# A change to a kernel

A Trainium2 kernel in Tile. Each change is traced through the code before it is run; then its result is given, and at the end why.

## The inputs

From the reference program:

~~~python
D_MODEL = 1024
BATCH = 1
SEQ = 512
DEPTH = 2
D_FF = 2816
N_SUB = 3
W_A = D_MODEL // 2
W_B = D_MODEL // 2
H_A = 8
DH_A = W_A // H_A
G_B = 8
DG_B = W_B // G_B
CONV_A = 4
CONV_B = 31
LRU_C = 8.0
W_C = D_MODEL
H_C = 8
DH_C = W_C // H_C
CHUNK = 128
EPS = 1e-6
kernel_name = "hybrid_rglru_conformer_gmlp_block"
_first_inputs = setup_inputs
_narrow_inputs = setup_inputs
~~~

The reference program's inputs, by name, type and shape:

~~~text
x: float32 [1, 512, 1024]
c: float32 [1, 1024]
ada_w: float32 [2, 1024, 9216]
ada_b: float32 [2, 9216]
norm_pre: float32 [2, 3, 1024]
norm_post: float32 [2, 3, 1024]
ffn_w13: float32 [2, 2, 1024, 5632]
ffn_w2: float32 [2, 2, 2816, 1024]
ab_w_in: float32 [1, 1024, 2048]
a_conv_w: float32 [1, 4, 512]
a_conv_b: float32 [1, 512]
a_gate_w: float32 [1, 8, 64, 128]
a_gate_b: float32 [1, 8, 128]
a_lam: float32 [1, 512]
b_conv_w: float32 [1, 31, 512]
b_conv_b: float32 [1, 512]
b_norm_g: float32 [1, 512]
b_norm_b: float32 [1, 512]
ab_w_out: float32 [1, 1024, 1024]
c_w_in: float32 [1, 1024, 2048]
c_b_in: float32 [1, 2048]
c_norm_g: float32 [1, 1024]
c_norm_b: float32 [1, 1024]
c_w_s: float32 [1, 8, 128, 128]
c_b_s: float32 [1, 8, 128]
c_w_out: float32 [1, 1024, 1024]
~~~

## The kernel

This version passes the check below. Parts that the changes do not touch are left out, as marked.

~~~python
from contextlib import ExitStack
import concourse.bass as bass
import concourse.tile as tile
from concourse import mybir
from concourse._compat import with_exitstack
F32 = mybir.dt.float32
F32R = mybir.dt.float32r
I32 = mybir.dt.int32
AF = mybir.ActivationFunctionType
ALU = mybir.AluOpType
ADD, SUB, MUL, MAX, MIN = ALU.add, ALU.subtract, ALU.mult, ALU.max, ALU.min
P = 128
D = 1024
T = 512
KT = D // P
CHUNKS = ((0, 7), (7, 14), (14, 22))
NPAIR = 22
EPS = 1e-6
NTAIL, MTAIL = 7, 7
NPART = 2
TMP, TMPH, CP = 4, 6, 2
NPE, NPOOL = 8, 11
ORDER = "v t0 g x0 t1 x1 s0 t2 x2 s1 t3 x3 s2 a0 s3 a1 a2 a3"
MANS = "PAVG"
AHEAD = 2
W_POOL, W_TAP = 1.404, 0.9
W_N = (0.5, 4.0, 0.2, 1.2, 0.3, 2.0, 0.3)
W_S = (5.02, 32.4)
GSQ = {2, 3}
HLAG = 2
HOLD = 1
LATE, LATE_Y = 3, 1
W_0, W_A, W_ST, W_BC, W_UP, W_SQ, W_H = 1.606, 0.51, 1.903, 0.459, 0.81, 2.2, 0.868
W_SQ1 = 0.8
WARM = (3, 8, 7, 10)
SPREAD = (1, 3)
NGRP = 7
LATEBG = 5
SKIP = 4
GEND = (0, 2, 4)
RS_K, RS_M, RS_LAM = 1595932672.0, 0.7968772241196176, 1.7184540125001495
RS_B = (-0.909977446949489, 0.8672014441568064, -0.9214060018510342, 1.468497630945705)
HALVES = ((0, 256), (256, 512))
MODS = {0: ((1, (1, 0, 2)), (2, (1, 0))), 2: ((2, (2,)), (3, (1, 0, 2))), 3: ((4, (1, 0, 2)), (5, (1, 0))), 5: ((5, (2,)),)}
KEEP = {0: (1, 2), 2: (3,), 3: (4, 5)}
def merge(*lists):
    return [x for _, _, x in sorted(((i + 0.5) / len(v), n, x) for n, v in enumerate(lists) for i, x in enumerate(v))]
_VEC = [
# ... lines 49 to 51 left out
_OFF = {}
# ... lines 53 to 56 left out
NVEC = _n
@with_exitstack
def trunk_kernel(ctx: ExitStack, tc: tile.TileContext, a: dict, out: bass.AP):
    nc = tc.nc
    V, S, PE, G = nc.vector, nc.scalar, nc.tensor, nc.gpsimd
    cst = ctx.enter_context(tc.tile_pool(name="cst", bufs=1))
    sb = ctx.enter_context(tc.tile_pool(name="sb", bufs=1))
    ps = ctx.enter_context(tc.tile_pool(name="ps", bufs=1, space=bass.MemoryType.PSUM))
    dram = ctx.enter_context(tc.tile_pool(name="dram", bufs=1, space=bass.MemoryType.DRAM))
    uid = [0]
    def nm(base):
        uid[0] += 1
        return f"{base}_{uid[0]}"
    def t_tmp(w=T):
        if w == 256:
            return sb.tile([P, w], F32, tag="tmph", bufs=TMPH, name=nm("tmph"))
        return sb.tile([P, w], F32, tag="tmp", bufs=TMP, name=nm("tmp"))
    def t_small(w):
        return sb.tile([P, w], F32, tag=f"small{w}", bufs=6, name=nm("sm"))
    def t_hid(dt=F32):
        return sb.tile([P, T], dt, tag="hid", bufs=16, name=nm("hid"))
    def t_y():
        return sb.tile([P, T], F32, tag="y", bufs=8, name=nm("y"))
    def t_raw():
        return sb.tile([P, 1024], F32, tag="raw", bufs=4, name=nm("raw"))
    def t_mm(shape=(P, T)):
        return ps.tile(list(shape), F32, tag="mm", bufs=6, name=nm("mm"))
    def t_st():
        return ps.tile([P, T], F32, tag="st", bufs=2, name=nm("st"))
    xs = [cst.tile([P, T], F32, name=f"x{f}") for f in range(KT)]
    crow = t_raw()
    nc.sync.dma_start(crow[0:1, :], a["c"])
    for f in range(KT):
        nc.sync.dma_start(xs[f], a["x"][f])
    vec = cst.tile([P, NVEC], F32, name="vec")
    def vc(name, i=0, w=None):
        o, n = _OFF[name]
        return vec[:, o + i : o + i + (n - i if w is None else w)]
    ones = cst.tile([P, P], F32, name="ones")
    V.memset(ones, 1.0)
    ident = cst.tile([P, P], F32, name="ident")
    G.affine_select(
        out=ident, in_=ones, pattern=[[-1, P]], compare_op=ALU.is_equal, fill=0.0, base=0, channel_multiplier=1
    )
    cb = cst.tile([P, D], F32, name="cb")
    modc = cst.tile([P, 144], F32, name="modc")
    drv = cst.tile([P, 144], F32, name="drv")
    def dcol(ph, typ, f, w=1):
        o = ph * 24 + typ * 8 + f
        return drv[:, o : o + w]
    def ada_block(ph, typ, f, w=None):
        i = ph * 24 + typ * 8 + f
        w = t_raw() if w is None else w
        nc.sync.dma_start(w, a["ada_w"][i])
        V.scalar_tensor_tensor(w, w, 0.5, cb, op0=MUL, op1=MUL, accum_out=modc[:, i : i + 1])
    def ada_fin(ph, typ, f, w):
        i = ph * 24 + typ * 8 + f
        m = modc[:, i : i + w]
        d = dcol(ph, typ, f, w)
        n = ph * 8 + f
        if w == 1:
            if typ == 0:
                V.tensor_scalar(d, m, vc("ada_b", i, 1), None, op0=ADD)
            else:
                V.tensor_scalar(d, m, b1[:, f : f + 1], vc("pre", n, 1), op0=ADD, op1=MUL)
            return
        if typ == 0:
            V.tensor_tensor(d, m, vc("ada_b", i, w), op=ADD)
            return
        V.tensor_tensor(m, m, vc("ada_b", i, w), op=ADD)
        V.scalar_tensor_tensor(d, m, 1.0, vc("pre" if typ == 1 else "post", n, w), op0=ADD, op1=MUL)
        if typ == 2 and ph % 3 != 1:
            V.tensor_scalar(d, d, 0.5, None, op0=MUL)
    def ada_jobs(ph, typs):
        jobs = []
        for typ in typs:
            for f in range(KT):
                def job(typ=typ, f=f):
                    ada_block(ph, typ, f)
                    if f == KT - 1:
                        ada_fin(ph, typ, 0, KT)
                jobs.append(job)
        return jobs
    bg = []
    fence = [None]
    def set_fence():
        fence[0] = next(i for i in reversed(nc.cur_bb.bb.instructions) if i.engine == nc.vector.engine)
    bgn, later = [0, 0, 0], []
    def set_slots(n, skip=0):
        bgn[:] = [n - skip, len(bg), -skip]
    def run_bg(every=False):
        n, total, i = bgn
        if i < 0:
            bgn[2] += 1
            return
        bgn[2] = i + 1
        stores, later[:] = later[:], []
        for go in stores:
            go()
        k = len(bg) if every else max(0, len(bg) - total * max(0, n - i - 1) // n)
        for _ in range(k):
            if fence[0] is None:
                bg.pop(0)()
            else:
                with tc.issue_after(fence[0]):
                    bg.pop(0)()
        if every:
            for go in later:
                go()
            later.clear()
    class Flow:
        def __init__(self):
            self.t, self.gens, self.busy = 0.0, [], False
        def tick(self, dt):
            self.t += dt
# ... lines 172 to 174 left out
            for g in list(self.gens):
                while g in self.gens and g[0] <= self.t:
                    w = next(g[1], None)
                    if w is None:
                        self.gens.remove(g)
                    else:
                        g[0] = max(g[0], self.t - 0.5) + w
            self.busy = False
        def start(self, gen, delay=0.0):
            self.gens.append([self.t + delay, gen])
        def flush(self):
            self.busy = True
            while self.gens:
                for _ in self.gens[0][1]:
                    pass
                self.gens.pop(0)
            self.busy = False
        def until(self, g, cond):
            self.busy = True
            while not cond():
                next(g)
            self.busy = False
    flow = Flow()
    def load_w(src, cols, eng=V):
        return split_w(fetch_w(src, cols), cols, eng)
    def fetch_w(src, cols):
        raw = t_raw()
        nc.sync.dma_start(raw[:, :cols], src)
        return raw
    def t_w():
        return (
            sb.tile([P, 1024], F32R, tag="wh", bufs=8, name=nm("wh")),
            sb.tile([P, 1024], F32R, tag="wl", bufs=8, name=nm("wl")),
        )
    def split_w(raw, cols, eng):
        wh, wl = t_w()
        S.activation(wh[:, :cols], raw[:, :cols], AF.Copy)
        eng.tensor_tensor(wl[:, :cols], raw[:, :cols], wh[:, :cols].bitcast(F32), op=SUB)
        return wh, wl
    def split(hi, lo, src, scale=None):
        if scale is None:
            S.activation(hi, src, AF.Copy)
            V.tensor_tensor(lo, src, hi.bitcast(F32), op=SUB)
        else:
            S.activation(hi, src, AF.Copy, scale=scale)
            V.scalar_tensor_tensor(lo, src, scale, hi.bitcast(F32), op0=MUL, op1=SUB)
    def mm3(o, w, c0, hi, lo, start, stop, shared=False):
        wh, wl = w[0][:, c0 : c0 + P], w[1][:, c0 : c0 + P]
        PE.matmul(o, lhsT=wh, rhs=hi, start=start, stop=False, skip_group_check=shared)
        PE.matmul(o, lhsT=wl, rhs=hi, start=False, stop=False, skip_group_check=shared)
        PE.matmul(o, lhsT=wh, rhs=lo, start=False, stop=stop, skip_group_check=shared)
        flow.tick(3 * o.shape[1] / 2400)
    def rsqrt(src, scale):
        w = src.shape[1]
        v, y, q, t = t_small(w), t_small(w), t_small(w), t_small(w)
        V.tensor_scalar(v, src, scale * RS_LAM, EPS * RS_LAM, op0=MUL, op1=ADD)
        V.tensor_scalar(y.bitcast(I32), v.bitcast(I32), -0.5, RS_K, op0=MUL, op1=ADD)
        V.tensor_tensor(q, y, y, op=MUL)
        if w <= 2:
            for i in range(w):
                c = slice(i, i + 1)
                V.tensor_scalar(q[:, c], q[:, c], v[:, c], -RS_M, op0=MUL, op1=ADD)
        else:
            V.tensor_tensor(q, q, v, op=MUL)
            V.tensor_scalar(q, q, -RS_M, None, op0=ADD)
        V.scalar_tensor_tensor(t, q, RS_B[0], q, op0=ADD, op1=MUL)
        V.scalar_tensor_tensor(t, t, RS_B[1], q, op0=ADD, op1=MUL)
        V.scalar_tensor_tensor(t, t, RS_B[2], q, op0=ADD, op1=MUL)
        V.scalar_tensor_tensor(y, t, RS_B[3], y, op0=ADD, op1=MUL)
        return y
    def rms_stat(ssq):
        n = ssq.w // P
        st = t_st()
        parts = [ssq.acc] + [t for t, _ in ssq.queue]
        for k, t in enumerate(parts):
            for i in range(n):
                PE.matmul(
                    st[:, i : i + 1], lhsT=t[:, i * P : (i + 1) * P], rhs=ones[:, 0:1],
                    start=(k == 0 and i == 0), stop=(k == len(parts) - 1), skip_group_check=True,
                )
        return rsqrt(st[:, :n], 1.0 / D)
    def rms_bcast(y):
        n = y.shape[1]
        bc = t_st()
        for i in range(n):
            PE.matmul(
                bc[:, i * P : (i + 1) * P], lhsT=y[:, i : i + 1].to_broadcast([P, P]), rhs=ident, start=True, stop=True
            )
        return bc[:, : n * P]
    hh = [cst.tile([P, T], F32R, name=f"hh{f}") for f in range(KT)]
    hl = [cst.tile([P, T], F32R, name=f"hl{f}") for f in range(KT)]
    class SumSq:
        def __init__(self, w, late):
            self.w, self.late = w, late
            self.n = 0
            self.acc = None
            self.queue = []
        def add(self, src):
            self.n += 1
            if self.n == 1:
                t = t_tmp(T) if self.w == T else sb.tile([P, 256], F32, tag="acc", bufs=3, name=nm("acc"))
                self.acc = t
            else:
                t = t_tmp(self.w)
            S.activation(t, src, AF.Square)
            if self.n > KT - self.late:
                self.queue.append((t, lambda: V.tensor_tensor(self.acc, self.acc, t, op=ADD)))
            elif self.n > 1:
                G.tensor_tensor(self.acc, self.acc, t, op=ADD)
        def finish(self):
            while self.queue:
                self.queue.pop(0)[1]()
    def pre_h(ph, f, bc, lo, hi, t):
        V.scalar_tensor_tensor(t, xs[f][:, lo:hi], dcol(ph, 1, f), bc, op0=MUL, op1=MUL)
        S.activation(hh[f][:, lo:hi], t, AF.Identity, bias=dcol(ph, 0, f))
        return lambda: V.scalar_tensor_tensor(
            hl[f][:, lo:hi], t, dcol(ph, 0, f), hh[f][:, lo:hi].bitcast(F32), op0=ADD, op1=SUB
        )
    have, spread_done = {}, set()
    def chain(ph, ys, ssq, lo, hi, last):
        if not (last and lo):
            ssq.finish()
        yield W_A
        y = rms_stat(ssq)
        yield W_ST
        bc = rms_bcast(y)
        yield W_BC
        sq = SumSq(hi - lo, LATE)
        def scaled(f):
            y = ys[f][:, lo:hi]
            V.scalar_tensor_tensor(y, y, dcol(ph, 2, f), bc, op0=MUL, op1=MUL)
        scaled(0)
        for f in range(KT):
            if f < KT - 1:
                scaled(f + 1)
            e = G if last and lo and f in GEND else V
            e.tensor_tensor(xs[f][:, lo:hi], xs[f][:, lo:hi], ys[f][:, lo:hi], op=ADD)
            if last:
                nc.sync.dma_start(out[f * P : (f + 1) * P, lo:hi], xs[f][:, lo:hi])
            else:
                sq.add(xs[f][:, lo:hi])
            yield W_UP
        if last:
            return
        if lo:
            yield W_SQ1
        else:
            sq.finish()
            yield W_SQ
        y = rms_stat(sq)
        yield W_ST
        bc = rms_bcast(y)
        spread_done.add((ph, lo))
        yield W_BC
        low = []
        for f in range(KT):
            low.append(pre_h(ph + 1, f, bc, lo, hi, ys[f][:, lo:hi]))
            if f >= HLAG:
                low.pop(0)()
                have[lo] += 1
            yield W_H
        for go in low:
            go()
            have[lo] += 1
            yield W_H / 2
    class Ready:
        def prepare(self):
            self.kept = {}
            def job(k):
                cols = self.cols
                w = load_w(self.src[k], cols)
                d = [dram.tile([P, cols], F32, tag=nm("kept"), name=nm("kept")) for _ in range(2)]
                self.kept[k] = d
                def store():
                    for i in range(2):
                        nc.sync.dma_start(d[i], w[i].bitcast(F32)[:, :cols])
                later.append(store)
            return [lambda k=k: job(k) for k in range(KT)]
        def bring(self, k):
            self.w[k] = t_w()
            for i in range(2):
                nc.sync.dma_start(self.w[k][i].bitcast(F32)[:, : self.cols], self.kept[k][i])
    class PairHead(Ready):
        def __init__(self, src, evac, n=3):
            self.src, self.evac_pair, self.n = src, evac, n
            self.cols = 2 * n * P
            self.w, self.raw = {}, {}
            self.banks = {}
        def fetch(self, k):
            self.raw[k] = fetch_w(self.src[k], 2 * self.n * P)
        def split(self, k, eng):
            self.w[k] = split_w(self.raw.pop(k), 2 * self.n * P, eng)
        def alloc(self, lo, hi):
            if hi - lo == T:
                prs = [(t_mm(), t_mm()) for _ in range(3)] + [(t_st(), t_st())]
                self.banks[lo] = [(g[:, :], u[:, :]) for g, u in prs]
                return False
            prs = [t_mm((P, 2, 256)) for _ in range(3)]
            self.banks[lo] = [(t[:, 0, :], t[:, 1, :]) for t in prs]
            return True
        def mm_start(self, k):
            ops = [(b, (2 * p + s) * P) for p in range(self.n) for s, b in enumerate(self.banks[0][p])]
            order = [(0, hh[k]), (0, hl[k]), (1, hh[k])]
            for i, (part, h) in enumerate(order):
                for b, c in ops:
                    PE.matmul(
                        b, lhsT=self.w[k][part][:, c : c + P], rhs=h, start=(k == 0 and i == 0),
                        stop=(k == KT - 1 and i == 2),
                    )
        def mm_last(self, k):
            ops = [(b, (2 * p + s) * P) for p in range(self.n) for s, b in enumerate(self.banks[0][p])]
            w = self.w[k]
            for b, c in ops:
                PE.matmul(b, lhsT=w[0][:, c : c + P], rhs=hh[k], start=False, stop=False)
            for b, c in ops:
                PE.matmul(b, lhsT=w[0][:, c : c + P], rhs=hl[k], start=False, stop=False)
                PE.matmul(b, lhsT=w[1][:, c : c + P], rhs=hh[k], start=False, stop=True)
        def mm_k(self, k, lo, hi, shared):
            for p in range(self.n):
                for s in range(2):
                    mm3(
                        self.banks[lo][p][s], self.w[k], (2 * p + s) * P, hh[k][:, lo:hi], hl[k][:, lo:hi],
                        start=(k == 0 and not (shared and s == 1)), stop=(k == KT - 1), shared=shared,
                    )
        def mm(self, lo, hi):
            shared = self.alloc(lo, hi)
            return [lambda k=k: self.mm_k(k, lo, hi, shared) for k in range(KT)]
        def evac(self, lo, hi):
            for p in range(self.n):
                self.evac_pair(p, *self.banks[lo][p], lo, hi)
    class FFN:
        def __init__(self, ph, n):
            self.ph = ph
            self.r, self.w2 = a[f"w13r{n}"], [a[f"w2{c}{n}"] for c in range(3)]
            self.hid = {}
            self.j0 = 4 if ph == 0 else 3
            self.head = PairHead(a[f"w13h{n}"], self.evac, self.j0)
        def evac(self, j, g, u, lo, hi):
            if j not in self.hid:
                self.hid[j] = (t_hid(F32R), t_hid(F32R))
            h, l = self.hid[j]
            t = t_tmp(hi - lo)
            S.activation(t, g, AF.Tanh, scale=0.5)
            V.scalar_tensor_tensor(t, t, 1.0, g, op0=ADD, op1=MUL)
            V.scalar_tensor_tensor(t, t, 0.5, u, op0=MUL, op1=MUL)
            split(h[:, lo:hi], l[:, lo:hi], t)
        def pair(self, j, last):
            wg = load_w(self.r[2 * (j - self.j0)], 1024)
            g = t_mm()
            for k in range(KT):
                mm3(g, wg, k * P, hh[k], hl[k], k == 0, k == KT - 1)
            if not last:
                run_bg()
            wu = load_w(self.r[2 * (j - self.j0) + 1], 1024)
            u = t_mm()
            for k in range(KT):
                mm3(u, wu, k * P, hh[k], hl[k], k == 0, k == KT - 1)
            self.evac(j, g, u, 0, T)
            if not last:
                run_bg()
        def down(self, c, f, w, lo, hi):
            o = t_mm((P, hi - lo))
            self.acc_j(o, c, w, lo, hi, range(*CHUNKS[c]))
            self.down_out(o, c, f, lo, hi)
        def down_two(self, c):
            j0, j1 = CHUNKS[c]
            part = []
            for f in range(2):
                part.append((t_mm(), self.w2_unit(c, f)))
                self.acc_j(part[f][0], c, part[f][1], 0, T, range(j0, j1 - 1))
                run_bg()
            for f, (o, w) in enumerate(part):
                self.acc_j(o, c, w, 0, T, [j1 - 1])
                self.down_out(o, c, f, 0, T)
        def acc_j(self, o, c, w, lo, hi, js):
            j0, j1 = CHUNKS[c]
            for j in js:
                h, l = self.hid[j]
                mm3(o, w, (j - j0) * P, h[:, lo:hi], l[:, lo:hi], j == j0, j == j1 - 1)
        def down_out(self, o, c, f, lo, hi):
            if c == 0:
                S.activation(self.ys[f][:, lo:hi], o, AF.Copy)
            else:
                V.tensor_tensor(self.ys[f][:, lo:hi], self.ys[f][:, lo:hi], o, op=ADD)
        def w2_unit(self, c, f):
            j0, j1 = CHUNKS[c]
            return load_w(self.w2[c][f], (j1 - j0) * P)
        def rest(self):
            self.ys = [t_y() for _ in range(KT)]
            self.ssq = [SumSq(256, LATE_Y) for _ in range(2)]
            set_slots(2 * (NPAIR - self.j0 - len(CHUNKS)) + 2 * KT + (LATEBG if self.ph == 0 else 0), SKIP if self.ph == 0 else 0)
            for c, (j0, j1) in enumerate(CHUNKS):
                for j in range(max(j0, self.j0), j1):
                    self.pair(j, j == j1 - 1)
                if c < 2:
                    self.down_two(c)
                for f in range(2, KT) if c < 2 else range(KT - NTAIL):
                    w = self.w2_unit(c, f)
                    self.down(c, f, w, 0, T)
                    run_bg()
                    if c == 2:
                        for i, (lo, hi) in enumerate(HALVES):
                            self.ssq[i].add(self.ys[f][:, lo:hi])
            self.wt = {f: self.w2_unit(2, f) for f in range(KT - NTAIL, KT)}
        def tail(self, i):
            lo, hi = HALVES[i]
            def step(f):
                self.down(2, f, self.wt[f], lo, hi)
                self.ssq[i].add(self.ys[f][:, lo:hi])
            return [lambda f=f: step(f) for f in range(KT - NTAIL, KT)]
    class Proj:
        def rest_proj(self):
            self.ys = [None] * KT
            self.ssq = [SumSq(256, LATE_Y) for _ in range(2)]
            for f in range(KT - MTAIL):
                w = load_w(self.wo[f], 1024)
                self.one(f, w, 0, T)
                for i, (lo, hi) in enumerate(HALVES):
                    self.ssq[i].add(self.ys[f][:, lo:hi])
            self.wt = {f: load_w(self.wo[f], 1024) for f in range(KT - MTAIL, KT)}
        def one(self, f, w, lo, hi):
            o = t_mm((P, hi - lo))
            for k in range(KT):
                mm3(o, w, k * P, self.pr[k][0][:, lo:hi], self.pr[k][1][:, lo:hi], k == 0, k == KT - 1)
            if self.ys[f] is None:
                self.ys[f] = t_y()
            S.activation(self.ys[f][:, lo:hi], o, AF.Copy)
        def tail(self, i):
            lo, hi = HALVES[i]
            def step(f):
                self.one(f, self.wt[f], lo, hi)
                self.ssq[i].add(self.ys[f][:, lo:hi])
            return [lambda f=f: step(f) for f in range(KT - MTAIL, KT)]
    def feat(src, w, c0=0):
        o = t_mm()
        for k in range(KT):
            mm3(o, w, c0 + k * P, hh[k], hl[k], k == 0, k == KT - 1)
        return o
    lows = {}
    def low_jobs(srcs):
        def job(key, src, cols):
            wl = load_w(src, cols)[1]
            lows[key] = dram.tile([P, cols], F32, tag=nm("low"), name=nm("low"))
            later.append(lambda: nc.sync.dma_start(lows[key], wl.bitcast(F32)[:, :cols]))
        return [lambda v=v: job(*v) for v in srcs]
    class MixAB(Proj):
        def __init__(self, ph):
            self.ph = ph
            self.wo = a["ab_out"]
            self.v = {}
            self.pr = [None] * KT
            self.head = PairHead(a["ab_h"], self.evac)
        def early(self):
            u = {"v": 0, "g": 1, **{f"x{j}": 2 + j for j in range(4)}, **{f"a{j}": 6 + j for j in range(4)}}
            src = lambda o: (a["ab_r"][u[o]], 1024) if o in u else (a["b_diag"][int(o[1])], NPE * P)
            return low_jobs([(o, *src(o)) for o in ORDER.split() if o[0] != "s"])
        def evac(self, j, val, gate, lo, hi):
            if j not in self.v:
                self.v[j] = t_y()
            t = t_tmp(hi - lo)
            S.activation(t, gate, AF.Tanh, scale=0.5)
            V.scalar_tensor_tensor(self.v[j][:, lo:hi], t, 1.0, val, op0=ADD, op1=MUL)
        def consts(self):
            self.bw = cst.tile([P, 124], F32, name="bw")
            V.tensor_scalar(self.bw, vc("bcw"), 0.5, None, op0=MUL)
            self.hb = cst.tile([P, 4], F32, name="hb")
            V.tensor_scalar(self.hb, vc("bnb"), 0.5, None, op0=MUL)
            self.grp = cst.tile([P, 2], F32, name="grp")
# ... lines 543 to 549 left out
            self.cen = cst.tile([P, P], F32, name="cen")
            V.tensor_tensor(self.cen, ident, blk, op=SUB)
            self.decay()
        def decay(self):
            lam = vc("lam")
            k = lambda n: cst.tile([P, 4], F32, name=n)
            x, n, r, e, q, s = k("dx"), k("dn"), k("dr"), k("de"), k("dq"), k("ds")
            it = cst.tile([P, 4], I32, name="di")
# ... lines 558 to 588 left out
            self.gbh = cst.tile([P, 8], F32, name="gbh")
            V.tensor_scalar(self.gbh[:, :4], vc("gbr"), 0.5, None, op0=MUL)
            V.tensor_scalar(self.gbh[:, 4:], vc("gbi"), 0.5, None, op0=MUL)
        def conv_pe(self, j, w):
            vh, vl = self.vs[j][:, :T], self.vs[j][:, T:]
            o = t_mm()
            for i in range(NPE):
                c = T - 2 * i
                mm3(o[:, 2 * i :], w, i * P, vh[:, :c], vl[:, :c], i == 0, i == NPE - 1)
            self.ad[j] = o
        def taps(self):
            rest = [s for s in range(2, 31) if s % 2 or s >= 2 * NPE]
            n = len(rest)
            pool = [s for i, s in enumerate(rest) if i * NPOOL // n != (i + 1) * NPOOL // n]
            return pool, [s for s in rest if s not in pool]
        def conv_pool(self):
            for j in range(4):
# ... lines 606 to 609 left out
                ap = t_hid()
                S.activation(ap[:, 0:1], v[:, 0:1], AF.Identity, bias=vc("bcb", j, 1), scale=0.0)
                S.activation(ap[:, 1:], v[:, : T - 1], AF.Identity, bias=vc("bcb", j, 1), scale=w(1))
                for s in self.taps()[0]:
                    q = sb.tile([P, T], F32, tag="cp", bufs=CP, name=nm("cp"))
                    S.activation(q[:, s:], v[:, : T - s], AF.Copy, scale=w(s))
                    G.tensor_tensor(ap[:, s:], ap[:, s:], q[:, s:], op=ADD)
                    yield W_POOL
                self.cv[j] = ap
        def conv_dve(self):
            for j in range(4):
                while j not in self.ad:
                    yield 0.3
                yield 0.3
                v, ad = self.v[j], self.ad[j]
                w = lambda s: self.bw[:, j * 31 + 30 - s : j * 31 + 31 - s]
                for s in self.taps()[1]:
                    V.scalar_tensor_tensor(ad[:, s:], v[:, : T - s], w(s), ad[:, s:], op0=MUL, op1=ADD)
                    yield W_TAP
                while j not in self.cv:
                    yield 0.3
                yield W_N[0]
                V.tensor_tensor(self.cv[j], self.cv[j], ad, op=ADD)
                flow.start(self.norm_b(j), W_N[1])
        def norm_b(self, j):
# ... lines 635 to 638 left out
            sq = t_tmp()
            S.activation(sq, c, AF.Square)
            cs = t_tmp()
            S.activation(cs, c, AF.Copy, scale=vc("bng", j, 1))
            yield W_N[3]
            st = t_st()
            for i in range(4):
                PE.matmul(
                    st[:, 2 * i : 2 * i + 2], lhsT=sq[:, i * P : (i + 1) * P], rhs=self.grp, start=True, stop=True
                )
            flow.t += 1.7
            yield W_N[4]
            y8 = rsqrt(st[:, :8], 1.0)
            ex = t_tmp()
            V.tensor_copy(ex.rearrange("p (i c) -> p i c", c=64), y8.unsqueeze(2).to_broadcast([P, 8, 64]))
            yield W_N[5]
            bc = t_st()
            for i in range(4):
                PE.matmul(
                    bc[:, i * P : (i + 1) * P], lhsT=ex[:, i * P : (i + 1) * P], rhs=ident, start=True, stop=True
                )
            flow.t += 0.85
            yield W_N[6]
            V.tensor_tensor(cs, cs, bc, op=MUL)
            yield 0.7
            t = t_tmp()
            S.activation(t, cs, AF.Tanh, bias=self.hb[:, j : j + 1], scale=0.5)
            S.activation(cs, cs, AF.Identity, bias=vc("bnb", j, 1))
            yield 1.4
            V.scalar_tensor_tensor(cs, t, 1.0, cs, op0=ADD, op1=MUL)
            yield 0.7
            h, l = t_hid(F32R), t_hid(F32R)
            S.activation(h, cs, AF.Copy, scale=0.5)
            yield 0.7
            V.scalar_tensor_tensor(l, cs, 0.5, h.bitcast(F32), op0=MUL, op1=SUB)
            self.pr[4 + j] = (h, l)
        def conv4(self, j, o):
            yield 0.2
            x = t_y()
            w = lambda s: vc("acw", j * 4 + 3 - s, 1)
            S.activation(x, o, AF.Identity, scale=w(0), bias=vc("acb", j, 1))
            yield 0.7
            for s in range(1, 4):
                V.scalar_tensor_tensor(x[:, s:], o[:, : T - s], w(s), x[:, s:], op0=MUL, op1=ADD)
                yield 0.7
            self.x[j] = x
        def gates(self, j):
            while j not in self.x:
                flow.tick(0.2)
            x = self.x[j]
            gr, gi = t_mm(), t_mm()
            PE.matmul(gr, lhsT=self.gw[0][:, j * P : (j + 1) * P], rhs=x, start=True, stop=True)
            PE.matmul(gi, lhsT=self.gw[1][:, j * P : (j + 1) * P], rhs=x, start=True, stop=True)
            flow.start(self.recur(j, x, gr, gi), 1.0)
            flow.tick(1.7)
        def recur(self, j, x, gr, gi):
            rt = t_raw()
            r, t = rt[:, :T], rt[:, T:]
            S.activation(r, gr, AF.Tanh, bias=self.gbh[:, j : j + 1], scale=0.5)
            S.activation(gi, gi, AF.Tanh, bias=self.gbh[:, 4 + j : 5 + j], scale=0.5)
            c = slice(j, j + 1)
            S.activation(t, r, AF.Tanh, scale=self.cq[:, c], bias=self.cq[:, c])
            S.activation(r, r, AF.Exp, scale=self.ch[:, c], bias=self.ch[:, c])
            yield 1.0
            V.scalar_tensor_tensor(x, gi, 1.0, x, op0=ADD, op1=MUL)
            yield 1.8
            V.scalar_tensor_tensor(t, r, 1.0, t, op0=ADD, op1=MUL)
            yield 0.6
            V.tensor_scalar(r, t, -1.0, 1.0, op0=MUL, op1=ADD)
            V.scalar_tensor_tensor(t, t, 2.0, t, op0=SUB, op1=MUL)
            yield 1.0
            if j % 2 == 0:
                while j + 1 not in self.sq:
                    yield 0.3
            self.sq.add(j)
            S.activation(t, t, AF.Sqrt, scale=-0.25)
            yield 2.0
            V.tensor_tensor(t, t, x, op=MUL)
            yield 0.6
            V.tensor_tensor_scan(x, r, t, 0.0, op0=MUL, op1=ADD)
            self.y[j] = x
        def gated(self, j, o):
            yield 0.2
            while j not in self.y or not self.sq >= GSQ:
                yield 0.3
            x = self.y[j]
# ... lines 725 to 729 left out
            yield 0.7
            S.activation(h, x, AF.Copy)
            yield 0.7
            V.tensor_tensor(l, x, h.bitcast(F32), op=SUB)
            self.pr[j] = (h, l)
        def evac3(self, val, gate):
            yield 0.2
            t = t_tmp()
            S.activation(t, gate, AF.Tanh, scale=0.5)
            yield 0.5
            v = t_y()
            V.scalar_tensor_tensor(v, t, 1.0, val, op0=ADD, op1=MUL)
            self.v[3] = v
            yield 0.7
            yield from self.vsplit(3)
        def vsplit(self, j):
            vs = sb.tile([P, 1024], F32R, tag="wl", bufs=8, name=nm("vs"))
            S.activation(vs[:, :T], self.v[j], AF.Copy, scale=0.5)
            yield 0.7
            V.scalar_tensor_tensor(vs[:, T:], self.v[j], 0.5, vs[:, :T].bitcast(F32), op0=MUL, op1=SUB)
            self.vs[j] = vs
        def rest(self):
            self.gw = [t_hid(), t_hid()]
            for i in range(2):
                nc.sync.dma_start(self.gw[i], a["gate_w"][:, i * T : (i + 1) * T])
            self.cv, self.ad, self.vs, self.x, self.y, self.sq = {}, {}, {}, {}, {}, set()
            r = lambda n: (a["ab_r"][n], 1024)
            d = lambda j: (a["b_diag"][j], NPE * P)
            unit_of = {"v": r(0), "g": r(1)}
            for j in range(4):
                unit_of[f"t{j}"], unit_of[f"x{j}"], unit_of[f"a{j}"] = d(j), r(2 + j), r(6 + j)
            order = ORDER.split()
            srcs = [(o, *unit_of[o]) for o in order if o in unit_of] + [(None, self.wo[f], 1024) for f in range(KT)]
            ready = []
            def loads():
                while srcs:
                    while len(ready) > AHEAD:
                        yield 0.3
                    key, src, cols = srcs.pop(0)
                    raw = fetch_w(src, cols)
                    wh, wl = t_w()
                    S.activation(wh[:, :cols], raw[:, :cols], AF.Copy)
                    if len(ready) > 1:
                        yield 1.0
                    if key in lows:
                        nc.sync.dma_start(wl.bitcast(F32)[:, :cols], lows[key])
                    else:
                        V.tensor_tensor(
                            wl[:, :cols], raw[:, :cols], wh[:, :cols].bitcast(F32), op=SUB
                        )
                    ready.append((wh, wl))
                    if len(ready) > 1:
                        yield 1.0
            ld = loads()
            flow.start(ld)
            def wait(cond):
                while not cond():
                    flow.tick(0.2)
            def unit():
                wait(lambda: ready)
                return ready.pop(0)
            def ax(j):
                flow.start(self.conv4(j, feat(None, unit())))
            def ag(j):
                flow.start(self.gated(j, feat(None, unit())))
            def taps(j):
                wait(lambda: j in self.vs)
                self.conv_pe(j, unit())
# ... lines 798 to 802 left out
            flow.start(self.vsplit(2), W_S[1])
            for o in order:
                if o == "v":
                    val = feat(None, unit())
# ... lines 807 to 813 left out
            for f in range(NPART):
                self.wt[f] = unit()
                part[f] = t_mm()
                for k in range(4):
                    wait(lambda: self.pr[k] is not None)
                    self.acc_k(part[f], f, [k], 0, T)
            for f in range(KT - MTAIL):
                for k in range(4, KT):
                    wait(lambda: self.pr[k] is not None)
                    self.acc_k(part[f], f, [k], 0, T)
                self.put(f, part[f], 0, T)
                for i, (lo, hi) in enumerate(HALVES):
                    self.ssq[i].add(self.ys[f][:, lo:hi])
            wait(lambda: self.pr[7] is not None)
            for f in range(NPART, KT):
                self.wt[f] = unit()
            flow.flush()
            self.part = part
        def acc_k(self, o, f, ks, lo, hi):
            for k in ks:
                mm3(
                    o, self.wt[f], k * P, self.pr[k][0][:, lo:hi], self.pr[k][1][:, lo:hi], k == 0,
                    k == KT - 1 and (hi == T or f >= NPART), shared=f < NPART,
                )
        def put(self, f, o, lo, hi):
            if self.ys[f] is None:
                self.ys[f] = t_y()
            S.activation(self.ys[f][:, lo:hi], o, AF.Copy)
        def tail(self, i):
            lo, hi = HALVES[i]
            def step(f):
                if f in self.part:
                    o = self.part[f][:, lo:hi]
                    self.acc_k(o, f, range(4, KT), lo, hi)
                else:
                    o = t_mm((P, hi - lo))
                    self.acc_k(o, f, range(KT), lo, hi)
                self.put(f, o, lo, hi)
                self.ssq[i].add(self.ys[f][:, lo:hi])
            return [lambda f=f: step(f) for f in range(KT - MTAIL, KT)]
    class MixC(Proj, Ready):
        def __init__(self, ph):
            self.ph = ph
            self.wo = a["c_out"]
            self.head = self
            self.src, self.cols = a["c_v"], 1024
            self.w, self.raw = {}, {}
            self.banks = {}
            self.v = {}
            self.pr = [None] * KT
# ... lines 864 to 868 left out
            def step(grp, k):
                if k == 0:
                    for g in grp:
                        self.banks[g] = t_mm()
                wh, wl = self.w[k]
                for t, fh in grp:
                    o = self.banks[t, fh]
                    h, l = hh[k][:, t * P : (t + 1) * P], hl[k][:, t * P : (t + 1) * P]
                    c = slice(fh * T, (fh + 1) * T)
                    PE.matmul(o, lhsT=h, rhs=wl[:, c], start=(k == 0), stop=False)
                    PE.matmul(o, lhsT=h, rhs=wh[:, c], start=False, stop=False)
                    PE.matmul(o, lhsT=l, rhs=wh[:, c], start=False, stop=(k == KT - 1))
                    flow.tick(3 * T / 2400)
            return [lambda g=g, k=k: step(g, k) for g in groups for k in range(KT)]
        def consts(self):
            self.bias = t_raw()
            nc.sync.dma_start(self.bias, a["c_bv"].partition_broadcast(P))
# ... lines 886 to 905 left out
        def evac(self, lo, hi):
            for t in range(lo // P, hi // P):
                stats = t_small(12)
                for fh in range(2):
                    self.v[t, fh] = t_hid()
                    v = self.v[t, fh]
                    V.tensor_tensor(v, self.banks[t, fh], self.bias[:, fh * T : (fh + 1) * T], op=ADD)
                    S.activation(v, v, AF.Gelu_apprx_tanh)
                    V.bn_stats(stats[:, 6 * fh : 6 * fh + 6], v)
                mv = t_small(2)
                V.bn_aggr(mv, stats)
                y = rsqrt(mv[:, 1:2], 1.0)
                for fh in range(2):
                    v = self.v[t, fh]
                    V.tensor_scalar(v, v, mv[:, 0:1], y, op0=SUB, op1=MUL)
# ... lines 921 to 937 left out
        def rest(self):
            self.spatial()
            u = {}
            for j in range(KT):
                o = feat(None, load_w(a["c_u"][j], 1024))
                u[j] = t_y()
                S.activation(u[j], o, AF.Gelu_apprx_tanh, bias=vc("cbu", j, 1))
                if j >= 2:
                    self.mixed(j - 2, u[j - 2])
            for j in range(KT - 2, KT):
                self.mixed(j, u[j])
            self.rest_proj()
    phases = [FFN(0, 0), MixAB(1), FFN(2, 1), FFN(3, 2), MixC(4), FFN(5, 3)]
    ph = phases[0]
    with tc.manual_schedule(engines={nc.tensor.engine, nc.vector.engine, nc.scalar.engine, nc.sync.engine}):
        tag = lambda t: sb.tile([P, 1024], F32, tag=t, bufs=8, name=nm("ad"))
        def spread(i):
            c = slice(i * T, (i + 1) * T)
            S.activation(cb[:, c], co[i], AF.Tanh, scale=0.5)
            V.scalar_tensor_tensor(cb[:, c], cb[:, c], 1.0, co[i], op0=ADD, op1=MUL)
# ... lines 958 to 961 left out
        def spin(n):
            for _ in range(n):
                PE.matmul(warm, lhsT=ones, rhs=xs[0], start=True, stop=True)
        sqs = [t_hid() for _ in range(KT)]
        st = t_st()
        blk = lambda f, typ: ada_block(0, typ, f, tag("wh" if typ else "wl"))
        def add(i, j):
            V.tensor_tensor(sqs[i], sqs[i], sqs[j], op=ADD)
        def stat(f, n):
            for i in range(4):
                PE.matmul(
                    st[:, i : i + 1], lhsT=sqs[f][:, i * P : (i + 1) * P], rhs=ones[:, 0:1],
                    start=(n == 0 and i == 0), stop=(n == 1), skip_group_check=True,
                )
# ... lines 976 to 982 left out
        def turn(n):
            for _ in range(n):
                PE.matmul(warm[:, :P], lhsT=ones, rhs=xs[0][:, :P], start=True, stop=True)
# ... lines 986 to 996 left out
        b1 = cst.tile([P, KT], F32, name="b1")
        V.tensor_scalar(b1, vc("ada_b", KT, KT), 1.0, None, op0=ADD)
        def fin(f):
            ada_fin(0, 1, f, 1)
            ada_fin(0, 0, f, 1)
        def norm(f, by):
            V.tensor_tensor(sqs[f], xs[f], by, op=MUL)
        rest = {}
        def high(f):
            S.activation(hh[f], sqs[f], AF.Identity, scale=dcol(0, 1, f), bias=dcol(0, 0, f))
            rest[f] = t_tmp()
            S.activation(rest[f], hh[f].bitcast(F32), AF.Identity, scale=-1.0, bias=dcol(0, 0, f))
        def low(f):
            V.scalar_tensor_tensor(hl[f], sqs[f], dcol(0, 1, f), rest.pop(f), op0=MUL, op1=ADD)
        bcs = t_hid()
        ph.head.fetch(0)
        def weights(f):
            raw = ph.head.raw.pop(f)
            wh, wl = ph.head.w[f] = t_w()
            S.activation(wh, raw, AF.Copy)
            return lambda: V.tensor_tensor(wl, raw, wh.bitcast(F32), op=SUB)
        fin(0)
        norm(0, bc)
        wlow = weights(0)
        S.activation(bcs, bc, AF.Copy)
        ph.head.alloc(0, T)
        for f in range(KT):
            if f:
                wlow = weights(f)
            high(f)
            parts = [wlow, lambda: low(f)]
            for go in parts if f < KT - 1 else parts[::-1]:
                go()
            if f < KT - 1:
                norm(f + 1, bcs)
                blk(f + 1, 1)
                blk(f + 1, 0)
                fin(f + 1)
                ph.head.fetch(f + 1)
            ph.head.mm_start(f) if f < NGRP else ph.head.mm_last(f)
        ph.head.evac(0, T)
    set_fence()
    for n, ph in enumerate(phases):
        last = n == len(phases) - 1
        if n == 0:
            bg.extend(ada_jobs(0, (2,)))
        jobs = [ada_jobs(m, typs) for m, typs in MODS.get(n, ())] + [phases[m].head.prepare() for m in KEEP.get(n, ())]
        if n == 0:
            jobs.append(phases[1].early())
        tail = []
        if n == 0:
            jobs[1], tail = jobs[1][:-LATEBG], jobs[1][-LATEBG:]
        bg.extend(merge(*jobs) + tail)
        eng = {"P": nc.tensor.engine, "A": nc.scalar.engine, "V": nc.vector.engine, "G": nc.gpsimd.engine}
        with tc.manual_schedule(engines={eng[e] for e in (MANS if n == 1 else "P")}):
            ph.rest()
        if n:
            run_bg(every=True)
        nxt = None if last else phases[n + 1]
        if hasattr(nxt, "consts"):
            with tc.issue_after(fence[0]):
                nxt.consts()
        with tc.manual_schedule(engines={nc.tensor.engine, nc.vector.engine}):
            free = 8 - len(ph.wt)
            units = [] if last else list(range(KT))
            for k in range(0 if last else free):
                nxt.head.bring(units.pop(0))
            for i, step in enumerate(ph.tail(0)):
                step()
                if n == 0:
                    run_bg(every=i == LATEBG - 1)
            have.update({0: 0, 256: 0})
            first = chain(n, ph.ys, ph.ssq[0], 0, 256, last)
            flow.start(first, W_0)
            for step in ph.tail(1):
                step()
                if units:
                    nxt.head.bring(units.pop(0))
            while units:
                nxt.head.bring(units.pop(0))
            def second_half():
                yield from chain(n, ph.ys, ph.ssq[1], 256, 512, last)
                if not last:
                    nxt.head.evac(0, 256)
            second = second_half()
            flow.start(second, W_0)
            if last:
                flow.flush()
                break
            steps, held = nxt.head.mm(0, 256), []
            for k, step in enumerate(steps):
                if k < KT:
                    flow.until(first, lambda: have[0] > k)
                held.append(step)
                if k < len(steps) - HOLD:
                    held.pop(0)()
            flow.until(second, lambda: (n, 256) in spread_done)
            for step in held:
                step()
            flow.until(second, lambda: have[256] > 0)
            for k, step in enumerate(nxt.head.mm(256, 512)):
                if k < KT:
                    flow.until(second, lambda: have[256] > k)
                step()
            flow.flush()
            nxt.head.evac(256, 512)
        set_fence()
def _lay_out(i):
    import numpy as np
    i = {k: np.asarray(v) for k, v in i.items()}
    col = lambda v: np.ascontiguousarray(v).reshape(-1, P).T
    o = {}
# ... lines 1109 to 1121 left out
    def kmajor(w, tiles):
        k = w.reshape(w.shape[0] // P, P, w.shape[1] // P, P)
        return k[:, :, tiles].reshape(k.shape[0], P, len(tiles) * P)
    def mmajor(w, tiles):
        k = w.reshape(w.shape[0] // P, P, w.shape[1] // P, P)
        return k[:, :, tiles].transpose(2, 1, 0, 3).reshape(len(tiles), P, k.shape[0] * P)
# ... lines 1128 to 1132 left out
        for c, (j0, j1) in enumerate(CHUNKS):
# ... lines 1134 to 1158 left out
def kernel(**inputs):
# ... lines 1160 to 1166 left out
    for name, v in _lay_out(inputs).items():
        arrays[f"in_{name}_dram"] = v
        args[name] = nc.dram_tensor(
            f"in_{name}_dram", v.shape, _mybir.dt.from_np(v.dtype), kind="ExternalInput"
        ).ap()
    out = nc.dram_tensor("out_0_dram", (D, T), F32, kind="ExternalOutput").ap()
# ... lines 1173 to 1177 left out
~~~

## The check

Each version is built for the chip and then run in the instruction-level simulator with its race detector on. The run must end, and the outputs must be finite and agree with the reference within bounds. A version can fail by a data race, a semaphore race, a deadlock, NaN or inf, wrong values, a read of memory that it has not written, or a refusal by the build. The simulator fills memory that was never written with NaN and refuses most reads of bytes that still belong to an earlier tile. Tile gives a tile its slot at its first write; tiles of one tag take their slots in the order in which the code first writes them, while other ready work may be reordered; a deadlock over slots is found when the kernel is built.

## Change 1, to the kernel above

~~~diff
--- before.py
+++ after.py
@@ -104,9 +104,12 @@
     def dcol(ph, typ, f, w=1):
         o = ph * 24 + typ * 8 + f
         return drv[:, o : o + w]
+    flip = [0]
     def ada_block(ph, typ, f, w=None):
         i = ph * 24 + typ * 8 + f
-        w = t_raw() if w is None else w
+        if w is None:
+            flip[0] ^= 1
+            w = sb.tile([P, 1024], F32, tag="wh" if flip[0] else "wl", bufs=8, name=nm("ad"))
         nc.sync.dma_start(w, a["ada_w"][i])
         V.scalar_tensor_tensor(w, w, 0.5, cb, op0=MUL, op1=MUL, accum_out=modc[:, i : i + 1])
     def ada_fin(ph, typ, f, w):
@@ -242,6 +245,22 @@
         V.scalar_tensor_tensor(t, t, RS_B[2], q, op0=ADD, op1=MUL)
         V.scalar_tensor_tensor(y, t, RS_B[3], y, op0=ADD, op1=MUL)
         return y
+    def rsqrt_bank(src, scale, bank):
+        w = src.shape[1]
+        y, q, t = [bank[:, 64 + 16 * i : 64 + 16 * i + w] for i in range(3)]
+        v, ys, qs, r = t_small(w), t_small(w), t_small(w), t_small(w)
+        V.tensor_scalar(v, src, scale * RS_LAM, EPS * RS_LAM, op0=MUL, op1=ADD)
+        for o in (y, ys):
+            V.tensor_scalar(o.bitcast(I32), v.bitcast(I32), -0.5, RS_K, op0=MUL, op1=ADD)
+        V.tensor_tensor(q, y, ys, op=MUL)
+        V.tensor_tensor(t, q, v, op=MUL)
+        for o in (q, qs):
+            V.tensor_scalar(o, t, -RS_M, None, op0=ADD)
+        V.scalar_tensor_tensor(t, q, RS_B[0], qs, op0=ADD, op1=MUL)
+        V.scalar_tensor_tensor(t, t, RS_B[1], qs, op0=ADD, op1=MUL)
+        V.scalar_tensor_tensor(t, t, RS_B[2], qs, op0=ADD, op1=MUL)
+        V.scalar_tensor_tensor(r, t, RS_B[3], ys, op0=ADD, op1=MUL)
+        return r
     def rms_stat(ssq):
         n = ssq.w // P
         st = t_st()
@@ -338,22 +357,24 @@
             have[lo] += 1
             yield W_H / 2
     class Ready:
-        def prepare(self):
-            self.kept = {}
+        def prepare(self, low_only=False):
+            self.kept, parts = {}, ((1,) if low_only else (0, 1))
             def job(k):
                 cols = self.cols
                 w = load_w(self.src[k], cols)
-                d = [dram.tile([P, cols], F32, tag=nm("kept"), name=nm("kept")) for _ in range(2)]
+                d = {i: dram.tile([P, cols], F32, tag=nm("kept"), name=nm("kept")) for i in parts}
                 self.kept[k] = d
                 def store():
-                    for i in range(2):
+                    for i in parts:
                         nc.sync.dma_start(d[i], w[i].bitcast(F32)[:, :cols])
                 later.append(store)
             return [lambda k=k: job(k) for k in range(KT)]
         def bring(self, k):
             self.w[k] = t_w()
-            for i in range(2):
-                nc.sync.dma_start(self.w[k][i].bitcast(F32)[:, : self.cols], self.kept[k][i])
+            if 0 not in self.kept[k]:
+                S.activation(self.w[k][0][:, : self.cols], fetch_w(self.src[k], self.cols)[:, : self.cols], AF.Copy)
+            for i, d in self.kept[k].items():
+                nc.sync.dma_start(self.w[k][i].bitcast(F32)[:, : self.cols], d)
     class PairHead(Ready):
         def __init__(self, src, evac, n=3):
             self.src, self.evac_pair, self.n = src, evac, n
@@ -527,7 +548,8 @@
         def early(self):
             u = {"v": 0, "g": 1, **{f"x{j}": 2 + j for j in range(4)}, **{f"a{j}": 6 + j for j in range(4)}}
             src = lambda o: (a["ab_r"][u[o]], 1024) if o in u else (a["b_diag"][int(o[1])], NPE * P)
-            return low_jobs([(o, *src(o)) for o in ORDER.split() if o[0] != "s"])
+            units = [(o, *src(o)) for o in ORDER.split() if o[0] != "s"]
+            return low_jobs(units + [(f"o{f}", self.wo[f], 1024) for f in range(KT)])
         def evac(self, j, val, gate, lo, hi):
             if j not in self.v:
                 self.v[j] = t_y()
@@ -648,7 +670,7 @@
                 )
             flow.t += 1.7
             yield W_N[4]
-            y8 = rsqrt(st[:, :8], 1.0)
+            y8 = rsqrt_bank(st[:, :8], 1.0, st)
             ex = t_tmp()
             V.tensor_copy(ex.rearrange("p (i c) -> p i c", c=64), y8.unsqueeze(2).to_broadcast([P, 8, 64]))
             yield W_N[5]
@@ -704,7 +726,7 @@
             yield 1.8
             V.scalar_tensor_tensor(t, r, 1.0, t, op0=ADD, op1=MUL)
             yield 0.6
-            V.tensor_scalar(r, t, -1.0, 1.0, op0=MUL, op1=ADD)
+            S.activation(r, t, AF.Identity, scale=-1.0, bias=ones[:, 0:1])
             V.scalar_tensor_tensor(t, t, 2.0, t, op0=SUB, op1=MUL)
             yield 1.0
             if j % 2 == 0:
@@ -759,7 +781,7 @@
             for j in range(4):
                 unit_of[f"t{j}"], unit_of[f"x{j}"], unit_of[f"a{j}"] = d(j), r(2 + j), r(6 + j)
             order = ORDER.split()
-            srcs = [(o, *unit_of[o]) for o in order if o in unit_of] + [(None, self.wo[f], 1024) for f in range(KT)]
+            srcs = [(o, *unit_of[o]) for o in order if o in unit_of] + [(f"o{f}", self.wo[f], 1024) for f in range(KT)]
             ready = []
             def loads():
                 while srcs:
@@ -1040,7 +1062,7 @@
         last = n == len(phases) - 1
         if n == 0:
             bg.extend(ada_jobs(0, (2,)))
-        jobs = [ada_jobs(m, typs) for m, typs in MODS.get(n, ())] + [phases[m].head.prepare() for m in KEEP.get(n, ())]
+        jobs = [ada_jobs(m, typs) for m, typs in MODS.get(n, ())] + [phases[m].head.prepare(n == 0) for m in KEEP.get(n, ())]
         if n == 0:
             jobs.append(phases[1].early())
         tail = []
~~~

### Trace

**1. Inventory, in diff order.**
- `ada_block`: the default staging tile moves from tag `raw` (4 slots) to tags `wh`/`wl` (8 slots each), alternating.
- `rsqrt_bank`: new. It keeps `y, q, t` in columns 64..71, 80..87 and 96..103 of a PSUM bank and takes four `small8` tiles.
- `Ready.prepare(low_only)`: stores only part 1 in DRAM. `bring` then rebuilds the high part from a `raw` tile on ScalarE.
- `early`: eight more `low_jobs`, keys `o0..o7`.
- `norm_b`: calls `rsqrt_bank(st[:, :8], 1.0, st)`.
- `recur`: `r = 1 - t` moves to ScalarE with `bias=ones[:, 0:1]`.
- `srcs`: keys `o{f}` replace `None`.
- Driver: `prepare(n == 0)`.

**2. Shape and space of the staging tile.** The new tile is `[P, 1024]` F32 under tags already sized 1024 × 4 bytes, and the opening code's `tag` helper uses the same form. SBUF does not grow.

**3. Operands of `rsqrt_bank`.** Does any VectorE instruction get two PSUM tensors? `(q, y, ys)` has `y` in PSUM and `ys` in SBUF. `(t, q, v)` has one, and `(t, q, RS_B[0], qs)` and `(t, t, ..., qs)` have one each. The last writes `r` from `t` and `ys`. By the Trainium skill's page on PSUM, a VectorE instruction may take one PSUM tensor input and its writes must be 4-byte; F32 and I32 both are. The last column, 103, is inside 512. Each region is written before it is read: `y` by the loop, `q` by the product, `t` by `q*v`. The statistics in columns 0..7 are read only by the first operation. Legal, and the arithmetic matches `rsqrt`.

**4. `recur` on ScalarE.** Identity with scale -1 and bias 1.0 gives `1 - t`. `ones` is memset at the top and stays allocated. The following VectorE write of `t` is a write after a read on another engine, and both are tracked tile accesses. This closes.

**5. The low parts.** `lows["o0".."o7"]` are written by jobs whose stores go through `later`. In phase 1, `loads` looks up `key in lows` while the program is traced, so the jobs must be traced before then. Phase 0 drains them in its tail by `run_bg(every=i == LATEBG - 1)`, which also flushes `later`. The names agree. For `bring`, `kept[k]` is now a dict: with `low_only` it has key 1 only, so the ScalarE copy writes the high part and the DMA the low part. For phases 3, 4 and 5 `n` is not 0, so both parts are stored.

**6. How many background jobs are left when phase 0's tail begins?** Jobs: `ada_jobs(0,(2,))` 8, `ada_jobs(1,...)` 24, `ada_jobs(2,(1,0))` 16, two `prepare` lists 16, and `early` 14 + 8 = 22. The total is 86; it was 78.
`set_slots` gets 2·(22-4-3) + 16 + 5 = 51 with skip 4, so `bgn = [47, 86, -4]`.
Calls in `rest`: pairs give 4 + 12 + 14 = 30, the downs of chunks 0 and 1 give 16, chunk 2 gives 1, together 47. Four are skipped, so `i` runs 0..42.
After `i = 42`, 86·4//47 = 7 jobs remain. Before the change it was 78·4//47 = 6.

**7. Which jobs are those?** The last five are the held-back `ada_jobs(2,(1,0))`. The two before them are the end of `merge`: keys 21.5/22 = 0.977 (`o7`) and 23.5/24 = 0.979 (an `ada_block` of phase 1). With 14 early jobs, 13.5/14 = 0.964, so the sixth remaining job was that `ada_block`. All six leftovers then used only `raw`. Now every leftover needs `wh` or `wl`.

**8. Are slots of `wh`/`wl` available there?** `rest` ends with `self.wt = {f: self.w2_unit(2, f) for f in range(KT - NTAIL, KT)}`: seven pairs, f = 1..7. They are read in `tail(0)` and again in `tail(1)`, so they stay allocated until `tail(1)`. Then `free = 8 - len(ph.wt)` = 1, and `nxt.head.bring(units.pop(0))` runs before `tail(0)` and takes the eighth slot of both tags. That pair stays until phase 1's `mm(256, 512)`. All 8 + 8 are occupied.

**9. First trip of the tail loop.** `step()` for f = 1 emits its matmuls and the VectorE `down_out`. Then `run_bg` at `i = 43`: k = 7 - 86·3//47 = 7 - 5 = 2. It emits `load_w` of `o7`, whose ScalarE copy needs a `wh` slot and whose `V.tensor_tensor(wl...)` needs that copy and a `wl` slot. Next comes an `ada_block`. The earliest release is `wt[1]`, after the PE matmuls of `tail(1)` with f = 1.

**10. Can PE reach that point?** The block is `manual_schedule(engines={nc.tensor.engine, nc.vector.engine})`, so PE and VectorE keep code order. VectorE sits at the `o7` subtraction; every later `down_out` follows it. PE computes `tail(0)` f = 2..7 into the six `mm` banks. Each is evacuated only by `V.tensor_tensor(self.ys[f]..., o, op=ADD)`, since c = 2. `tail(1)` f = 1 needs a seventh bank, so it waits for VectorE's evacuation of f = 2, which waits behind the `o7` subtraction, which waits for `wt[1]`'s slot, which waits for `tail(1)` f = 1. The ring is closed. The matmuls of `chain`, interleaved on PE, depend on the same blocked VectorE work and offer no way out.

**11. Could the order of the tag escape it?** The tiles of `bring(0)` are first written earlier in the code than those of `o7`, so they get the last slots. Were `o7` absent, the five late `ada_block`s would meet the same full tags, with their VectorE operation likewise in code order. The ring does not hang on the merge position.

**12. Other phases.** At `if n: run_bg(every=True)`, seven pairs are held and one slot of each tag is free, before any `bring`. Leftover jobs can pass one by one there. Only phase 0 runs jobs after `bring`.

**13. Weighing.** The PSUM arithmetic, the ScalarE rewrite and the DRAM low parts hold up. The move of late background work onto fully occupied weight tags gives a slot cycle on every schedule, and it would be met while the build allots slots, before any simulation. The forecast is a deadlock. Parts of `norm_b`, `rest` and `tick` are left out, but the ring uses printed lines only.

Verdict before the run: it deadlocks (chance of passing: 4 in 100).

### Result

The version deadlocked.

~~~text
DeadlockException: Deadlock detected!
Tile hid_731_3911 (needed by I-3913, InstDMACopy from kernel.py::776) is waiting for a slot of tag 'hid' of pool 'sb' (bufs=16); all of that tag's slots are held by hid_428_2108, hid_429_2109, hid_446_2195, hid_447_2196, hid_473_2291, hid_474_2292, hid_492_2380, hid_493_2381, hid_514_2468, hid_515_2469, hid_537_2561, hid_538_2562, hid_560_2652, hid_561_2653, hid_576_2730, hid_577_2731.
Tile wh_619_2942 (needed by I-2944, InstActivation from kernel.py::214) is waiting for a slot of tag 'wh' of pool 'sb' (bufs=8); all of that tag's slots are held by wh_592_2787, wh_595_2793, wh_598_2799, wh_601_2805, wh_604_2811, wh_607_2817, wh_610_2823, wh_613_2904.
Tile raw_674_3334 (needed by I-3335, InstDMACopy from kernel.py::205) is waiting for a slot of tag 'raw' of pool 'sb' (bufs=4); all of that tag's slots are held by raw_618_2940, raw_650_3190, raw_657_3233, raw_665_3283.
Tile mm_641_3142 (needed by I-3143, InstMatmult from kernel.py::226) is waiting for a slot of tag 'mm' of pool 'ps' (bufs=6); all of that tag's slots are held by mm_624_2952, mm_628_2988, mm_632_3023, mm_635_3056, mm_637_3085, mm_639_3114.
If the tiles on a line above must be live at the same time, raise bufs= for their tag or give some of them another tag.
  line 1195, in kernel: with _tile.TileContext(nc) as tc:
~~~

## Trying a fix

Steps 8 to 10 found it: `wh_619` is `o7`'s, `wh_592` to `wh_610` are `self.wt`, `wh_613` is `bring(0)`, and `mm_641` is the seventh bank. All seven leftovers must avoid `wh`/`wl`: hold seven `ada_block` jobs back and stage them in `raw`.

~~~diff
--- before.py
+++ after.py
@@ -105,8 +105,10 @@
         o = ph * 24 + typ * 8 + f
         return drv[:, o : o + w]
-    flip = [0]
+    flip, late = [0], [False]
     def ada_block(ph, typ, f, w=None):
         i = ph * 24 + typ * 8 + f
-        if w is None:
+        if w is None and late[0]:
+            w = t_raw()
+        elif w is None:
             flip[0] ^= 1
             w = sb.tile([P, 1024], F32, tag="wh" if flip[0] else "wl", bufs=8, name=nm("ad"))
@@ -1068,5 +1070,5 @@
         tail = []
         if n == 0:
-            jobs[1], tail = jobs[1][:-LATEBG], jobs[1][-LATEBG:]
+            jobs[1], tail = jobs[1][:-LATEBG - 2], jobs[1][-LATEBG - 2:]
         bg.extend(merge(*jobs) + tail)
         eng = {"P": nc.tensor.engine, "A": nc.scalar.engine, "V": nc.vector.engine, "G": nc.gpsimd.engine}
@@ -1080,4 +1082,5 @@
                 nxt.consts()
         with tc.manual_schedule(engines={nc.tensor.engine, nc.vector.engine}):
+            late[0] = n == 0
             free = 8 - len(ph.wt)
             units = [] if last else list(range(KT))
~~~

The total stays 86, so 7 jobs still remain, now exactly the held `ada_block`s; `o7` is traced before `self.wt`. Their `raw` slots turn over on VectorE without the weights. `bring(0)` must wait for `o7`'s low tile until its store, traced later in the tail; that DMA needs no occupied slot and SyncE is not in code order there. The residual risk is the unrun PSUM arithmetic and slots in later phases. Chance of passing: 83 in 100.

The patched version passed the check.

The run confirms that seven `ada_block`s on `raw` pass where `o7` and the rest on `wh`/`wl` deadlocked; it was not on a chip. The patch cures the fault for the check. It gives up part of the change: seven of phase 0's 48 background `ada_block`s return to `raw`. The longer hold-back and the `raw` staging were not tested apart.

## Why change 1 failed

A job traced between the tiles that fill a tag and the step that frees one must not need that tag, if an engine kept in code order has to pass the job first. This follows here from the eight slots per tag, the six `mm` banks and the manual order of VectorE and PE. Before the change the jobs left for `tail(0)` were six `ada_block`s on `raw`, whose slots do not wait for `self.wt`.

On a chip. The build stops while the instructions are being ordered, so no program exists and nothing reaches a chip.

The trace in hindsight. The forecast was right: steps 6 to 10 decided it, and the result confirms them. Step 11, that the late `ada_block`s alone would also close the ring, was not run by itself; the patched version moves them to `raw` too. The deadlock settled nothing about `rsqrt_bank` or the ScalarE rewrite in steps 3 and 4, but the patched version leaves both unchanged and passed. The ring needs no left-out line.

To carry over. When background work gains jobs or its tiles change tag, recount which jobs are left at each later call. Compare their tags with the slots that long-lived tiles hold there, and check whether an in-order engine must pass those jobs before a slot is freed.
